# A change to a kernel

A Trainium2 kernel in raw Bass. Each change is traced through the code before it is run; then its result is given, and at the end why.

## The inputs

From the reference program:

~~~python
D_MODEL = 1024
BATCH = 1
SEQ = 1024
DEPTH = 1
DEC_BATCH = 8
DEC_SEQ = 8
PAST_LEN = 1024
PAGE_SIZE = 128
N_HEADS = 16
HEAD_DIM = 64
N_KV_HEADS = 4
GQA_GROUP = N_HEADS // N_KV_HEADS
WINDOW = 128
ATTN_BLOCK = WINDOW
Q_DIM = N_HEADS * HEAD_DIM
KV_DIM = N_KV_HEADS * HEAD_DIM
N_BUCKETS = 32
MAX_EXACT = N_BUCKETS // 2
MAX_DISTANCE = 128
D_CONV = D_MODEL
CONV_WIDTH = 31
N_GROUPS = 4
EXPERTS_PER_GROUP = 8
N_EXPERTS = N_GROUPS * EXPERTS_PER_GROUP
TOP_K = 2
D_EXPERT = 256
MOE_BLOCK = 128
EPS = 1e-6
IN_DIM = 2 * D_CONV + Q_DIM + 2 * KV_DIM + 2 * D_MODEL
SPLITS = [D_CONV, 2 * D_CONV, 2 * D_CONV + Q_DIM, 2 * D_CONV + Q_DIM + KV_DIM,
          2 * D_CONV + Q_DIM + 2 * KV_DIM, 2 * D_CONV + Q_DIM + 2 * KV_DIM + D_MODEL]
kernel_name = "hybrid_conformer_swa_hmoe_step"
_drawn_inputs = setup_inputs
def setup_inputs(seed: int = 0) -> dict:
    key = jax.random.key(seed)
    ks = jax.random.split(key, 28)
    def nrm(k, shape, scale):
        return jax.random.normal(k, shape, jnp.float32) * scale
    return {
        "x_prompt": nrm(ks[0], (BATCH, SEQ, D_MODEL), 1.0),
        "x_sample": nrm(ks[1], (DEC_BATCH, DEC_SEQ, D_MODEL), 1.0),
        "state_conv": nrm(ks[2], (DEC_BATCH, CONV_WIDTH - 1, D_CONV), 0.5),
        "cache_k": nrm(ks[3], (DEC_BATCH, WINDOW, N_KV_HEADS, HEAD_DIM), 1.0),
        "cache_v": nrm(ks[4], (DEC_BATCH, WINDOW, N_KV_HEADS, HEAD_DIM), 1.0),
        "norm_attn_g": 1.0 + nrm(ks[5], (D_MODEL,), 0.05),
        "w_in": nrm(ks[6], (D_MODEL, IN_DIM), D_MODEL ** -0.5),
        "q_norm_g": 1.0 + nrm(ks[7], (HEAD_DIM,), 0.05),
        "k_norm_g": 1.0 + nrm(ks[8], (HEAD_DIM,), 0.05),
        "rel_bias": nrm(ks[9], (N_BUCKETS, N_HEADS), 0.5),
        "attn_sinks": nrm(ks[10], (N_HEADS,), 0.5),
        "w_dw": nrm(ks[11], (CONV_WIDTH, D_CONV), CONV_WIDTH ** -0.5),
        "b_dw": nrm(ks[12], (D_CONV,), 0.02),
        "conv_ln_g": 1.0 + nrm(ks[13], (D_CONV,), 0.05),
        "conv_ln_b": nrm(ks[14], (D_CONV,), 0.02),
        "w_conv_out": nrm(ks[15], (D_CONV, D_MODEL), D_CONV ** -0.5),
        "b_conv_out": nrm(ks[16], (D_MODEL,), 0.02),
        "w_attn_out": nrm(ks[17], (Q_DIM, D_MODEL), Q_DIM ** -0.5),
        "w_out": nrm(ks[18], (D_MODEL, D_MODEL), D_MODEL ** -0.5),
        "norm_ffn_g": 1.0 + nrm(ks[19], (D_MODEL,), 0.05),
        "w_grp": nrm(ks[20], (D_MODEL, N_GROUPS), D_MODEL ** -0.5),
        "b_grp": nrm(ks[21], (N_GROUPS,), 0.01),
        "w_router": nrm(ks[22], (D_MODEL, N_EXPERTS), D_MODEL ** -0.5),
        "b_router": nrm(ks[23], (N_EXPERTS,), 0.01),
        "w_gate": nrm(ks[24], (N_EXPERTS, D_MODEL, D_EXPERT), D_MODEL ** -0.5),
        "w_up": nrm(ks[25], (N_EXPERTS, D_MODEL, D_EXPERT), D_MODEL ** -0.5),
        "w_down": nrm(ks[26], (N_EXPERTS, D_EXPERT, D_MODEL), D_EXPERT ** -0.5),
    }
def setup_inputs(seed=0):
    import zlib
    import numpy as np
    out = dict(_drawn_inputs(seed))
    spreads = {}
    factors = {'q_norm_g': 2.931,
     'attn_sinks': 7.774,
     'conv_ln_b': 3.376,
     'b_grp': 23.667,
     'b_router': 2.704}
    for name, (base, spread) in spreads.items():
        noise = np.random.default_rng([zlib.crc32(name.encode()), seed]).standard_normal(out[name].shape)
        drawn = base * np.exp(spread * noise) if base else spread * noise
        out[name] = jnp.asarray(drawn.astype(out[name].dtype))
    for name, factor in factors.items():
        out[name] = (out[name] * factor).astype(out[name].dtype)
    return out
~~~

## The kernel

This version passes the check below. Parts that the changes do not touch are left out, as marked.

~~~python
from contextlib import ExitStack
import numpy as np
import concourse.bass as bass
from concourse import mybir
F32 = mybir.dt.float32
F16 = mybir.dt.float16
I32 = mybir.dt.int32
U32 = mybir.dt.uint32
ALU = mybir.AluOpType
ACT = mybir.ActivationFunctionType
AX = mybir.AxisListType
ds = bass.ds
P = 128
D = 1024
KC = D // P
# ... lines 16 to 21 left out
THIRD = 364
TM = 3 * THIRD
# ... lines 24 to 26 left out
HD, NH, NKV = 64, 16, 4
# ... lines 28 to 38 left out
GLU_W = HIST + SEQ + NSEQ * SLEN
# ... lines 40 to 42 left out
NE = NG * EPG
DE = 256
# ... lines 45 to 52 left out
S_X, S_W, S_H = 64.0, 128.0, 32.0
UNSCALE = 1.0 / (S_X * S_W)
# ... lines 55 to 57 left out
def mm3(pe, out, stat, mov, start, stop):
    pe.matmul(out, stat[0], mov[0], start=start, stop=False)
    pe.matmul(out, stat[0], mov[1], start=False, stop=False)
    return pe.matmul(out, stat[1], mov[0], start=False, stop=stop)
# ... lines 62 to 67 left out
def attention_phase(nc, sem, g, A):
    with ExitStack() as c:
# ... lines 70 to 126 left out
        w_high, w_low, sum_done, mean_done, rstd_done, xg_done, xT_done, x_high, xT_free = (
            sem("n_" + n) for n in ("w_high", "w_low", "sum", "mean", "rstd", "xg", "xT", "high", "xT_free"))
# ... lines 129 to 150 left out
        head_rows = (slice(0, HD), slice(HD, P))
# ... lines 152 to 158 left out
        def _(sp):
# ... lines 160 to 168 left out
            sp.dma_start(g.ident[:], A["c_ident"]).then_inc(id_ld, 16)
# ... lines 170 to 250 left out
        def _(act):
# ... lines 252 to 256 left out
            def w_cut(k):
                act.wait_ge(w_ld[k % 4], 16 * (k // 4 + 1))
                act.activation(w_h[:, k], w_in[k % 4], ACT.Copy, scale=S_W).then_inc(w_high, 1)
            def x_turned(t):
                act.wait_ge(xT_done, t + 1)
                act.activation(g.xnT_h[:, :, t * P:(t + 1) * P], psT[:], ACT.Copy, scale=S_X).then_inc(x_high, 1)
            def early_piece(t, nb):
                act.wait_ge(proj_done, 3 * t + nb + 1)
                act.activation(qkv[:, t, nb * 512:(nb + 1) * 512], early_banks[3 * t + nb], ACT.Copy,
                               scale=UNSCALE).then_inc(proj_free, 1)
            def piece(t, nb):
                act.wait_ge(proj_done, 3 * t + nb + 1)
                act.activation(slot(qkv, t)[:, nb * 512:(nb + 1) * 512], psP[:], ACT.Copy,
                               scale=UNSCALE).then_inc(proj_free, 1)
# ... lines 271 to 275 left out
            def turned(dst, use):
                act.wait_ge(T_done, use + 1)
                act.activation(dst, psT[:], ACT.Copy, scale=S_X).then_inc(T_high, 1)
            def split_qkv(t):
                act.wait_ge(T_done, use_q(t) + 1)
                act.activation(qT_h[:], psT[:], ACT.Copy, scale=gq64[:, 0:1]).then_inc(T_high, 1)
                act.wait_ge(kT_done, t + 1)
                act.wait_ge(o_done, 4 * t)
                act.activation(kT_h[:, ds(t % 2, 1)].rearrange("p a k n -> p (a k) n"), psO[:], ACT.Copy,
                               scale=S_X).then_inc(kv_high, 1)
                act.activation(slot(v_h, t), slot(qkv, t)[:, D + KVW:QKVW], ACT.Copy, scale=S_X).then_inc(kv_high, 1)
# ... lines 287 to 328 left out
            def turned_p(t, grp, first):
# ... lines 330 to 333 left out
                act.activation(pT_h[:, grp % 2, 0:n], psT[:, 0:n], ACT.Copy, scale=S_X).then_inc(T_high, 1)
# ... lines 335 to 514 left out
        def _(pe):
# ... lines 516 to 520 left out
            def x_turn(t):
# ... lines 522 to 524 left out
                for k in range(KC):
                    last = pe.transpose(psT[:, k, :], xg[:, t % 2, k * P:(k + 1) * P], g.ident[:])
                last.then_inc(xT_done, 1)
            def early_pieces(t, pair, some=(0, 1, 2)):
                pe.wait_ge(w_low, 2 * pair + 2)
                for nb in some:
                    if t == 1 and pair == 0 and nb == 2:
                        pe.wait_ge(dist_done, 1)
                    cols = slice(nb * 512, (nb + 1) * 512)
                    for k in (2 * pair, 2 * pair + 1):
                        last = mm3(pe, early_banks[3 * t + nb], (g.xnT_h[:, k, t * P:(t + 1) * P], g.xnT_l[:, k, t * P:(t + 1) * P]),
                                   (w_h[:, k, cols], w_l[:, k, cols]), k == 0, k == KC - 1)
                    if pair == 3:
                        last.then_inc(proj_done, 1)
            def half_piece(t, nb, half):
                if half == 0:
                    pe.wait_ge(proj_free, 3 * t + nb)
                cols = slice(nb * 512, (nb + 1) * 512)
                for k in range(half * KC // 2, (half + 1) * KC // 2):
                    last = mm3(pe, psP[:], (g.xnT_h[:, k, ds(t * P, P)], g.xnT_l[:, k, ds(t * P, P)]),
                               (w_h[:, k, cols], w_l[:, k, cols]), k == 0, k == KC - 1)
                if half:
                    last.then_inc(proj_done, 1)
            def turn_qk(t):
                pe.wait_ge(T_free, use_q(t))
                pe.wait_ge(qn_done, 2 * t + 2)
                for k in range(KC):
                    last = pe.transpose(psT[:, k, :], qn[:, k * P:(k + 1) * P], g.ident[:])
# ... lines 553 to 555 left out
                for grp in range(NKV):
                    last = pe.transpose(psO[:, grp, :], k2[:, grp].rearrange("p a d -> p (a d)"), g.ident[:])
# ... lines 558 to 573 left out
            def turn_o(t):
                pe.wait_ge(T_free, use_o(t))
                pe.wait_ge(o_norm, 4 * t)
                for k in range(KC):
                    last = pe.transpose(psT[:, k, :], o_n[:, k * P:(k + 1) * P], g.ident[:])
                last.then_inc(T_done, 1)
            def turn_p(t, grp, first):
# ... lines 581 to 583 left out
                if first:
                    for r in range(GQ):
                        last = pe.transpose(psT[:, r, :], prob[:, s, r, P:], g.ident[:])
                else:
                    for r in range(GQ):
                        for own in range(2):
                            last = pe.transpose(psT[:, 2 * r + own, :], prob[:, s, r, own * P:(own + 1) * P],
                                                g.ident[:])
                last.then_inc(T_done, 1)
            def values(t, grp, first):
# ... lines 594 to 597 left out
                for r in range(GQ):
                    for own in range(1 if first else 0, 2):
                        tk = t if own else t - 1
                        j = place_of(r) if first else 2 * place_of(r) + own
                        last = mm3(pe, psO[:, r, 0:HD], (pT_h[:, grp % 2, j, :], pT_l[:, grp % 2, j, :]),
# ... lines 603 to 683 left out
            for k in range(KC):
                last = pe.transpose(psT[:, k, :], o_n[:, k * P:(k + 1) * P], g.ident[:])
            last.then_inc(T_done, 1)
def conv_phase(nc, sem, g, A):
    with ExitStack() as c:
# ... lines 689 to 697 left out
        th = region[:, 2 * GLU_W:2 * GLU_W + TM]
# ... lines 699 to 753 left out
        def sample_oT(buf, r):
            rows = slice((r % 2) * HD, (r % 2 + 1) * HD)
# ... lines 756 to 763 left out
        th_done, a_out, glu_done = sem("c_th"), sem("c_aout"), sem("c_glu")
# ... lines 765 to 878 left out
        def _(act):
            def cut(n, pos):
                act.wait_ge(w_ld, 16 * n + 16)
                act.activation(w_h[:, pos], slot32(n).rearrange("p (k m) -> p k m", k=KC), ACT.Copy,
                               scale=S_W).then_inc(w_high, 1)
            def glu_b(k):
                act.wait_ge(b_mm, k + 1)
                act.wait_ge(glu_done, 2 * k)
                act.activation(thirds(th), psb[:, :, 0:THIRD], ACT.Tanh, scale=0.5 * UNSCALE).then_inc(th_done, 1)
            def glu_a(k):
                act.wait_ge(a_mm, k + 1)
                act.activation(thirds(a_s), psa[:, :, 0:THIRD], ACT.Copy, scale=0.5 * UNSCALE).then_inc(a_out, 1)
            def first_taps(k, p):
# ... lines 892 to 900 left out
                act.activation(y_odd[:, p], glu[:, p, 1:1 + SEQ], ACT.Copy,
                               scale=taps[:, ds(k, 1), 1:2].rearrange("p a b -> p (a b)")).then_inc(odd_done, 1)
            def sample_taps(k, p):
# ... lines 904 to 907 left out
                for j in range(TAPS):
# ... lines 909 to 913 left out
                    else:
                        act.activation(out, seqs[:, :, j:j + DSEQ], ACT.Copy, scale=tap).then_inc(prod_done, 1)
            def gate_a_leaves(k):
                act.wait_ge(ga_mm, k + 1)
                act.wait_ge(ga_st, 16 * k)
                act.activation(thirds(gate[:]), psb[:, :, 0:THIRD], ACT.Tanh, scale=0.5 * UNSCALE).then_inc(ga_out, 1)
                act.wait_ge(ga_out, k + 1)
                act.dma_start(A["gates"][ds(k, 1)].rearrange("a p n -> (a p) n"), gate[:]).then_inc(ga_st, 16)
            def gate_b_leaves(i, bank):
                act.wait_ge(ex_mm, 2 * i + 1)
                act.wait_ge(v_st, 16 * i)
                act.activation(thirds(gate_b[:]), bank[:, :, 0:THIRD], ACT.Tanh, scale=0.5 * UNSCALE).then_inc(gb_out, 1)
# ... lines 926 to 928 left out
            def sample_operands():
                act.wait_ge(s_q_mm, 1)
                for a in range(2):
                    act.activation(s_qT_h[a * HD:(a + 1) * HD], ps_q[:, a], ACT.Copy,
                                   scale=g.gq64[0:HD, 0:1]).then_inc(s_q_high, 1)
                act.wait_ge(s_k_mm, 1)
                for a in range(2):
                    act.activation(s_kn_h[a * HD:(a + 1) * HD], ps_k[:, a], ACT.Copy, scale=S_X).then_inc(s_kn_high, 1)
                act.activation(s_kT_h, g.s_kT, ACT.Copy, scale=S_X).then_inc(s_kT_high, 1)
                cut(1, 1)
                act.activation(s_v_h, g.s_v, ACT.Copy, scale=S_X).then_inc(s_v_high, 1)
                for h in range(2):
                    act.activation(s_vn_h[:, h], g.v_s[HS * h:HS * h + HS, :], ACT.Copy, scale=S_X).then_inc(s_vn_high, 1)
# ... lines 942 to 948 left out
            def sample_probs():
                for bank in range(2):
                    act.wait_ge(s_pT_mm, bank + 1)
                    act.activation(s_pT_h[:, 4 * bank:4 * bank + 4], ps_t[:, bank], ACT.Copy, scale=S_X).then_inc(s_pT_high, 1)
            def sample_new_probs():
                for bank in range(2):
                    act.wait_ge(s_pn_mm, bank + 1)
                    act.activation(s_pn_h[:, 4 * bank:4 * bank + 4], ps_n[:, bank], ACT.Copy, scale=S_X).then_inc(s_pn_high, 1)
            def sample_out():
                act.wait_ge(s_oT_mm, 1)
                for r in range(GQ):
                    act.activation(sample_oT(g.oT_h, r), sample_oT_ps(r), ACT.Copy, scale=S_X).then_inc(s_oT_high, 1)
# ... lines 961 to 1011 left out
            act.activation(rstd[:, 0:SEQ].rearrange("p (s n) -> p s n", s=2), psm[:], ACT.Copy).then_inc(r_done, 1)
            act.activation(rstd[:, SEQ:TM], psb_rstd, ACT.Copy).then_inc(r_done, 1)
            def swish(k):
                act.wait_ge(z_done, k + 1)
                act.activation(slot(work, k), row(y, k), ACT.Tanh, scale=halves[:, 0, ds(k, 1)],
# ... lines 1017 to 1019 left out
            def swish_high(k):
                act.wait_ge(u_done, k + 1)
                act.activation(row(g.caT_h, k), row(y, k), ACT.Copy, scale=0.5 * S_X).then_inc(hi_done, 1)
# ... lines 1023 to 1039 left out
            def merged_out(j, s):
                n = 3 * j + s
                act.wait_ge(m_mm, n + 1)
                act.activation(m_conv[:, n % 2], m_banks[n % 4], ACT.Identity, scale=UNSCALE,
                               bias=m_bias[:, j:j + 1]).then_inc(m_out, 1)
            def merged_high(j, s):
                n = 3 * j + s
                act.wait_ge(m_done, n + 1)
                act.activation(g.mT_h[:, j, s * THIRD:(s + 1) * THIRD], m_sum[:, n % 2], ACT.Copy,
                               scale=0.5 * S_X).then_inc(m_hi, 1)
            def cut_out(j):
                act.wait_ge(m_o_ld, 16 * j + 16)
                act.activation(g.wo_h[:, j], o32, ACT.Copy, scale=S_W).then_inc(m_o_high, 1)
# ... lines 1053 to 1067 left out
        def _(dve):
# ... lines 1069 to 1082 left out
            def chunk(k, p):
                dve.wait_ge(th_done, k + 1)
                dve.wait_ge(a_out, k + 1)
                dve.wait_ge(hist_ld, 16 * k + 16)
                dve.scalar_tensor_tensor(glu[:, p, HIST:HIST + SEQ], th[:, 0:SEQ], 1.0, a_s[:, 0:SEQ],
                                         op0=ALU.add, op1=ALU.mult).then_inc(glu_done, 1)
                seqs = glu[:, p, HIST + SEQ:].rearrange("p (b n) -> p b n", b=NSEQ)
                dve.scalar_tensor_tensor(seqs[:, :, HIST:], th[:, SEQ:T].rearrange("p (b i) -> p b i", b=NSEQ), 1.0,
                                         a_s[:, SEQ:T].rearrange("p (b i) -> p b i", b=NSEQ),
                                         op0=ALU.add, op1=ALU.mult).then_inc(glu_done, 1)
            def sample_operands():
                for a in range(2):
                    rows = slice(a * HD, (a + 1) * HD)
# ... lines 1096 to 1099 left out
                for a in range(2):
                    rows = slice(a * HD, (a + 1) * HD)
# ... lines 1102 to 1137 left out
            def sample_probs():
                for bank in range(2):
                    dve.wait_ge(s_pT_high, bank + 1)
                    dve.scalar_tensor_tensor(s_pT_l[:, 4 * bank:4 * bank + 4], ps_t[:, bank], S_X,
                                             s_pT_h[:, 4 * bank:4 * bank + 4], op0=ALU.mult,
                                             op1=ALU.subtract).then_inc(s_pT_low, 1)
            def sample_new_probs():
                for bank in range(2):
                    dve.wait_ge(s_pn_high, bank + 1)
                    dve.scalar_tensor_tensor(s_pn_l[:, 4 * bank:4 * bank + 4], ps_n[:, bank], S_X,
                                             s_pn_h[:, 4 * bank:4 * bank + 4], op0=ALU.mult,
# ... lines 1149 to 1276 left out
            def merged_sum(j, s):
# ... lines 1278 to 1284 left out
                dve.scalar_tensor_tensor(m_sum[:, n % 2], gates[:, j % 2, 1, s * THIRD:(s + 1) * THIRD], UNSCALE,
# ... lines 1286 to 1305 left out
        def _(pe):
            def product(n, pos, out, done, by_col, some=(0, 1, 2)):
                pe.wait_ge(w_low, n + W32)
                for s in some:
                    cols = slice(s * THIRD, (s + 1) * THIRD)
                    for k in range(KC):
                        last = mm3(pe, out[:, s, 0:THIRD], (w_h[:, pos, k], w_l[:, pos, k]),
                                   (by_col[0][:, k, cols], by_col[1][:, k, cols]), k == 0, k == KC - 1)
# ... lines 1314 to 1316 left out
            def mean():
# ... lines 1318 to 1320 left out
                for n in range(2):
                    cols = slice(n * 512, (n + 1) * 512)
                    pe.matmul(psm[:, n], ones[:], y_sum[:, cols], start=True, stop=False)
                    pe.matmul(psm[:, n], ones[:], y[:, KC - 1, cols], start=False, stop=True)
# ... lines 1325 to 1332 left out
            def spread():
                pe.wait_ge(root_done, 1)
                pe.wait_ge(cent, 2 * KC)
                for t in range(NC):
                    n = min(P, TM - t * P)
                    out = psm[:, t // 4, t % 4 * P:t % 4 * P + P] if t < NC - 1 else psb_rstd
                    last = pe.matmul(out, token_rstd[:, t:t + 1].to_broadcast([P, P]), g.ident[:, 0:n], start=True, stop=True)
                last.then_inc(spread_mm, 1)
            def half(j):
                return slice(HD * (j // 2), HD * (j // 2) + HD)
            def sample_turn():
                for h in range(NH):
                    out = ps_q[:, h // 8].rearrange("d b (h i) -> d b h i", h=8)[:, :, h % 8]
                    last = pe.transpose(out, g.q_s[0:TS, h * HD:(h + 1) * HD], g.ident[0:TS, 0:TS])
                last.then_inc(s_q_mm, 1)
                for grp in range(NKV):
                    last = pe.transpose(ps_k[:, grp // 2, grp % 2], g.k_s[0:TS, grp * HD:(grp + 1) * HD], g.ident[0:TS, 0:TS])
                last.then_inc(s_k_mm, 1)
            def sample_scores():
# ... lines 1352 to 1354 left out
                for grp in range(NKV):
                    r, heads = half(grp), slice(32 * (grp % 2), 32 * (grp % 2) + 32)
                    if grp > 1:
                        pe.wait_ge(s_logit, 2 * (grp - 1))
                    for h in range(2):
                        out = ps_s[:, grp % 2, h]
                        for b4 in range(4):
                            b = 4 * h + b4
                            stat = tuple(q[r, b, heads] for q in (s_qT_h, s_qT_l))
                            mm3(pe, out[32 * b4:32 * b4 + 32, 0:WIN], stat,
                                (s_kT_h[r, (grp % 2) * NSEQ + b, :], s_kT_l[r, (grp % 2) * NSEQ + b, :]), True, True)
                            last = mm3(pe, out[32 * b4:32 * b4 + 32, WIN:SW], stat,
# ... lines 1367 to 1369 left out
            def sample_turn_probs():
                pe.wait_ge(s_exp, SU)
                for bank in range(2):
                    for i in range(4):
                        last = pe.transpose(ps_t[:, bank, i], s_p[:, 4 * bank + i, 0:WIN], g.ident[:])
                    last.then_inc(s_pT_mm, 1)
            def sample_turn_new():
                for bank in range(2):
                    pe.wait_ge(s_pT_low, bank + 1)
                    for i in range(4):
                        last = pe.transpose(ps_n[:, bank, i], s_p[:, 4 * bank + i, WIN:SW], g.ident[:])
                    last.then_inc(s_pn_mm, 1)
            def sample_values():
# ... lines 1383 to 1385 left out
                for u in range(SU):
                    grp, h = u // 2, u % 2
                    cols = slice(grp * HD, (grp + 1) * HD)
                    for b4 in range(4):
                        rows = slice(32 * b4, 32 * b4 + 32)
                        mm3(pe, ps_o[rows, u], (s_pT_h[:, u, rows], s_pT_l[:, u, rows]),
                            (s_v_h[:, 4 * h + b4, cols], s_v_l[:, 4 * h + b4, cols]), True, False)
                        last = mm3(pe, ps_o[rows, u], (s_pn_h[:, u, rows], s_pn_l[:, u, rows]),
                                   (s_vn_h[:, h, cols], s_vn_l[:, h, cols]), False, True)
                last.then_inc(s_o_mm, 1)
            def sample_turn_out():
                pe.wait_ge(s_o_norm, 1)
                for u in range(SU):
                    out = ps_oT[:, u // 4, :, HS * (u % 4):HS * (u % 4) + HS].rearrange("d r (b i) -> d b r i", i=DSEQ)
                    last = pe.transpose(out, s_on[:, u], g.ident[:])
                last.then_inc(s_oT_mm, 1)
            def keep_warm(n, bank, from_):
                for i in range(n):
                    pe.matmul(bank, from_[:, i % KC, 0:P], from_[:, i % KC, 0:512], start=True, stop=True)
            def first_chunk():
# ... lines 1406 to 1413 left out
                pe.wait_ge(th_done, 1)
# ... lines 1415 to 1421 left out
            def chunk(u, p, first=False):
# ... lines 1423 to 1431 left out
                pe.wait_ge(th_done, k + 1)
# ... lines 1433 to 1465 left out
            def merged(j, s):
# ... lines 1467 to 1474 left out
                cols = slice(s * THIRD, (s + 1) * THIRD)
                for k in range(KC):
                    if n == 0:
                        pe.wait_ge(lo_done, k + 1)
                    last = mm3(pe, m_banks[n % 4], (w_h[:, pos, k], w_l[:, pos, k]),
                               (g.caT_h[:, k, cols], g.caT_l[:, k, cols]), k == 0, k == KC - 1)
# ... lines 1481 to 1483 left out
                    merged(j, s)
            pe.wait_ge(v_out, 8)
            keep_warm(14, psa[:, 0], g.caT_h)
def ffn_phase(nc, sem, g, A):
    with ExitStack() as c:
        def sb(name, shape, dt):
            return c.enter_context(nc.sbuf_tensor(name, shape, dt))
        def ps(name, shape, dt):
            return c.enter_context(nc.psum_tensor(name, shape, dt))
        GU = 2 * DE
        HK = KC // 2
        W_GU, W_DN = KC * GU, 2 * D
        wo_h, wo_l = g.wo_h, g.wo_l
        xnT_f = g.xnT[:].rearrange("p a k n -> p (a k n)").bitcast(F32)
        big_f = g.big[:]
        gu32_a = sb("e_gu32", [P, 2, KC, GU], F32)
        d32_a = sb("e_d32", [P, 2, 2, D], F32)
        gu32 = [gu32_a[:, 0], gu32_a[:, 1]] + [s[:, 0:W_GU].rearrange("p (k n) -> p k n", k=KC) for s in (xnT_f, big_f)]
        d32 = [d32_a[:, 0], d32_a[:, 1]] + [s[:, W_GU:W_GU + W_DN].rearrange("p (k n) -> p k n", k=2)
                                            for s in (xnT_f, big_f)]
        gu = sb("e_gu", [P, 2, 2, KC, GU], F16)
        d = sb("e_d", [P, 2, 2, 2, D], F16)
# ... lines 1506 to 1512 stand in the diff
                            for a in range(2))
        xT = big_f[:, rest:rest + 2 * D].bitcast(F16).rearrange("p (b a k n) -> p b a k n", b=2, a=2, k=KC)
        xT_h, xT_l = xT[:, 0], xT[:, 1]
        pairs = big_f[:, rest + 2 * D:rest + 2 * D + 2 * NBLK].rearrange("p (b a) -> p b a", a=2)
        idx = sb("e_idx", [P, 2], U32)
        idx_y = sb("e_idx_y", [P, 2], U32)
        r_h = sb("o_r_h", [P, KC, RP], F16)
        r_l = sb("o_r_l", [P, KC, RP], F16)
        rb = sb("o_rb", [P, RP], F32)
        hn = sb("o_hn", [P, 2, D], F32)
        y_o = hn
        room = sb("o_room", [P, W_GU + W_DN], F32)
        gu32.append(room[:, 0:W_GU].rearrange("p (k n) -> p k n", k=KC))
        d32.append(room[:, W_GU:].rearrange("p (k n) -> p k n", k=2))
        x_in = room[:, 0:3 * D].rearrange("p (a n) -> p a n", a=3)
        gain = room[:, 3 * D:4 * D]
        hnT_f = room[:, 4 * D:5 * D]
        hnT = hnT_f.bitcast(F16).rearrange("p (a k n) -> p a k n", a=2, k=KC)
        hnT_h, hnT_l = hnT[:, 0], hnT[:, 1]
        small = room[:, 5 * D:]
        lg = small[:, 0:TT * RP].rearrange("p (t n) -> p t n", n=RP)
# ... lines 1534 to 1557 left out
        both = sb("r_both", [P, TT, NE], F16)
        prior = sb("r_prior", [P, 2, NE], F16)
        prior_f = sb("r_prior_f", [P, NE], F32)
        rank = sb("r_rank", [P, 2, TT], F32)
        rank_i = sb("r_rank_i", [P, 2, TT], I32)
        level = sb("r_level", [P, 2, TT], I32)
        base = sb("r_base", [P, 2, TT], F32)
        dest = sb("r_dest", [P, 2, TT], U32)
        pair = sb("r_pair", [P, 2, TT, 2], F32)
        below_T = sb("r_below_T", [P, TT], F32)
        table = sb("r_table", [P, NE], U32)
        part = sb("r_part", [P, NE], F32)
        in_slot = xnT_f[:, rest + 2 * D + 2 * DE:rest + 2 * D + 4 * DE].bitcast(F16).rearrange("p (k t n) -> p k t n", k=2, t=4)
        at_expert = upper[:].bitcast(F16).rearrange("p (k t n) -> p k t n", k=2, t=4)
        ctl = sb("r_ctl", [1, NBLK + NOV + 1], I32)
        r_h_f, r_l_f = (buf[:].rearrange("p k n -> p (k n)").bitcast(F32) for buf in (r_h, r_l))
        cnt = r_h_f[0:1, 0:5 * NE].rearrange("p (a n) -> p a n", a=5)
        cnt_i = r_l_f[0:1, 0:NE + 2].bitcast(I32)
        late = r_l_f[0:1, 2 * NE:2 * NE + 4 * NOV].rearrange("p (a n) -> p a n", a=4)
        cmp = hnT_f[0:1, 0:NOV * NE].rearrange("p (b n) -> p b n", b=NOV)
        psH = ps("o_psH", [P, 2, D], F32)
        psT = ps("o_psT", [P, KC, P], F32)
        psM = ps("o_psM", [P, 512], F32)
        psN = ps("o_psN", [P, 512], F32)
# ... lines 1582 to 1590 stand in the diff
        x_ld = (sem("o_x_ld0"), sem("o_x_ld1"), sem("o_x_ld2"))
        mm, h_done, sum_done, mean_done, rstd_done, hn_done, hn_st, h_st = (
            sem("o_" + n) for n in ("mm", "h", "sum", "mean", "rstd", "hn", "hn_st", "h_st"))
        T_done, T_high, T_low, l_mm, l_done, r_cut = (
            sem("o_" + n) for n in ("T", "T_high", "T_low", "l_mm", "l", "r_cut"))
        picked_done = sem("r_picked")
        in_slot_done, table_mm, table_done = sem("r_in_slot"), sem("r_table_mm"), sem("r_table_done")
        step, gexp, gexp_out, eexp, eexp_out, both_done, rank_mm, slots_done, toks, scat, ctl_done = (
            sem("r_" + n) for n in ("step", "gexp", "gexp_out", "eexp", "eexp_out", "both", "rank_mm", "slots", "toks",
                                    "scat", "ctl"))
        pairs_ld, late_ld, xg_zero, all_out = sem("e_pairs_ld"), sem("e_late_ld"), sem("e_xg_zero"), sem("e_all_out")
        gather_go, scatter_go = sem("e_gather_go"), sem("e_scatter_go")
        gu_ld = tuple((sem("e_gu_ld0" + n), sem("e_gu_ld1" + n)) for n in "abcdx")
        d_ld = tuple(sem("e_d_ld" + n) for n in "abcdx")
        xg_ld = (sem("e_xg_ld0"), sem("e_xg_ld1"))
# ... lines 1606 to 1614 stand in the diff
        ROUNDS = 5
        STATIC = 4 * ROUNDS + 8
        BATCHES = ((0, 4), (4, 7), (7, TT))
        PICKS = (1, 2, 4)
        MARKS = (1, 3, 6)
        def staged(b):
            if b < 7:
                return ((0, 16), (1, 16), (0, 32), (1, 32), (2, 16), (3, 16), (4, 16))[b]
            f = (b - 7) % 5
            return f, 16 * ((b - 7) // 5) + (48 if f < 2 else 32)
        def staged_up(q, v):
            return q + 1, 16 * v + (32 if q == 0 else 16)
        def staged_down(q, v):
            return q, 16 * v + (32 if q < 2 else 16)
        def token(b):
            return pairs.bitcast(U32)[:, ds(b, 1), 0]
        def weight(b):
            return pairs[:, ds(b, 1), 1]
        def rounds(eng):
            eng.wait_ge(ctl_done, 1)
            return eng.value_load(ctl[0:1, NBLK + NOV:NBLK + NOV + 1], min_val=6, max_val=6 + NOV // 2)
        @block.sync
        def _(sp):
# ... lines 1638 to 1645 left out
            def load_up(b, f, half, used=0):
                if used:
                    sp.wait_ge(gu_low[half], used)
                sp.dma_start(gu32[f][:, halves[half]], A[("w_gu0", "w_gu1")[half]][b].rearrange("p (k n) -> p k n", k=HK)
# ... lines 1650 to 1740 left out
        def _(pool):
# ... lines 1742 to 1757 left out
            def gather_static(b):
                if b > 1:
                    pool.wait_ge(xT_done, b - 1)
# ... lines 1761 to 1763 left out
            def scatter_static(b):
                pool.wait_ge(y_out, b + 1)
# ... lines 1766 to 1769 left out
            def gather(b, p, u):
# ... lines 1771 to 1773 left out
                pool.wait_ge(xT_done, b - 1)
# ... lines 1775 to 1778 left out
            def scatter(b, p, u):
# ... lines 1780 to 1782 left out
                pool.wait_ge(y_out, b + 1)
# ... lines 1784 to 1821 left out
        def _(act):
            def turned(t):
                act.wait_ge(T_done, t + 1)
                act.wait_ge(l_mm, t)
                act.activation(hnT_h, psT[:], ACT.Copy, scale=S_X).then_inc(T_high, 1)
            def squares(t):
                act.wait_ge(h_done, t + 1)
                act.wait_ge(mean_done, t)
                if t > 1:
                    act.wait_ge(hn_st, 16 * (t - 1))
                act.activation(hn[:, t % 2], x_in[:, t % 3], ACT.Square, accum_out=ss[:]).then_inc(sum_done, 1)
            def exps(n):
                a, b = BATCHES[n]
                act.wait_ge(gexp, PICKS[n])
                act.activation(gex[:, a:b], gex[:, a:b], ACT.Exp).then_inc(gexp_out, 1)
                act.wait_ge(eexp, PICKS[n])
                act.activation(ratio[:, a:b], ratio[:, a:b], ACT.Exp).then_inc(eexp_out, 1)
            def cut(load, p, half):
                f, need = load
                act.wait_ge(gu_ld[f][half], need)
                act.activation(gu_h[:, p, halves[half]], gu32[f][:, halves[half]], ACT.Copy,
                               scale=S_W).then_inc(gu_high[half], 1)
            def cut_down(load, p):
                f, need = load
                act.wait_ge(d_ld[f], need)
                act.activation(d_h[:, p], d32[f], ACT.Copy, scale=S_W).then_inc(d_high, 1)
            def rows(b, p):
# ... lines 1849 to 1865 stand in the diff
                    act.wait_ge(y_st[p], 16 * u)
# ... lines 1867 to 1872 stand in the diff
                rows(b + 2, p)
                hidden(b)
                cut(up, p, 1)
                if not first or p:
                    cut_down(down, 1 - p)
            act.wait_ge(r_ld, 16)
            act.activation(r_h[:], r32, ACT.Copy, scale=S_W).then_inc(r_cut, 1)
            for t in range(TT):
                if t:
                    turned(t - 1)
                squares(t)
                if t == TT - 1:
                    act.activation(xg.rearrange("p a (m n) -> p (a m) n", n=P), g.ident[:].unsqueeze(1).to_broadcast([P, 2 * KC, P]),
                                   ACT.Copy, scale=0.0).then_inc(xg_zero, 1)
                if t == 1:
                    cut(staged(0), 0, 0)
                    cut(staged(0), 0, 1)
                if t == 2:
                    cut_down(staged(0), 0)
                    cut(staged(1), 1, 0)
                if t == 3:
                    cut(staged(1), 1, 1)
# ... lines 1895 to 1924 left out
        def _(dve):
# ... lines 1926 to 1930 left out
            def residual(t):
                dve.wait_ge(mm, t + 1)
                dve.wait_ge(x_ld[t % 3], 16 * (t // 3 + 1))
                dve.scalar_tensor_tensor(x_in[:, t % 3], psH[:, t % 2], UNSCALE, x_in[:, t % 3], op0=ALU.mult,
# ... lines 1935 to 1945 left out
            def logits(t):
                dve.wait_ge(l_mm, t + 1)
                dve.scalar_tensor_tensor(lg[:, t], psL, UNSCALE, rb[:], op0=ALU.mult, op1=ALU.add).then_inc(l_done, 1)
# ... lines 1949 to 2004 left out
            def tokens(n):
                dve.wait_ge(table_mm, n + 1)
                if n == 0:
                    dve.tensor_scalar(part[:], psS, float(T), None, ALU.add).then_inc(table_done, 1)
                else:
                    dve.wait_ge(table_done, n)
                    dve.tensor_tensor(part[:] if n == 1 else table[:], psS, part[:], ALU.add).then_inc(table_done, 1)
            def shares(n):
# ... lines 2013 to 2020 left out
                dve.tensor_scalar(pair[:, 0, a:b, 1], den[:, 2, a:b], 1.0 / (S_H * S_W), None, ALU.mult)
                done(dve.scalar_tensor_tensor(pair[:, 1, a:b, 1], den[:, 2, a:b], 1.0 / (S_H * S_W), ratio[:, a:b],
# ... lines 2023 to 2069 left out
                done(dve.tensor_reduce(late[:, 1], cmp, AX.X, ALU.add))
                done(dve.tensor_tensor(late[:, 1], which, late[:, 1], ALU.subtract))
                done(dve.scalar_tensor_tensor(late[:, 1], late[:, 1], float(NE), late[:, 0], op0=ALU.mult, op1=ALU.add))
                done(dve.tensor_scalar(late[:, 1], late[:, 1], float(NE), float(NCOL - 1), ALU.add, ALU.min))
                done(dve.tensor_scalar(late[:, 0], late[:, 0], float(NE - 1), None, ALU.min))
                dve.tensor_copy(ctl[:, 0:NE], iota[0:1, 0:NE])
                for spare in range(2):
                    dve.tensor_copy(ctl[:, NE:NBLK].rearrange("p (b a) -> p b a", a=2)[:, :, spare], late[:, 0])
                dve.tensor_copy(ctl[:, NBLK:NBLK + NOV], late[:, 1])
                done(dve.tensor_scalar(cnt_i[:, NE:NE + 1], cnt[:, 1, NE - 1:NE], 13.0, None, ALU.add))
                dve.tensor_scalar(ctl[:, NBLK + NOV:], cnt_i[:, NE:NE + 1], 1, None, ALU.arith_shift_right).then_inc(ctl_done, 1)
            def low(b, load, p, half):
                dve.wait_ge(gu_high[half], b + 1)
                dve.scalar_tensor_tensor(gu_l[:, p, halves[half]], gu32[load[0]][:, halves[half]], S_W,
                                         gu_h[:, p, halves[half]], op0=ALU.mult,
                                         op1=ALU.subtract).then_inc(gu_low[half], 1)
            def low_down(b, load, p):
                dve.wait_ge(d_high, b + 1)
                dve.scalar_tensor_tensor(d_l[:, p], d32[load[0]], S_W, d_h[:, p], op0=ALU.mult,
                                         op1=ALU.subtract).then_inc(d_low, 1)
            def rows(b, p):
                dve.wait_ge(xT_high, b + 1)
# ... lines 2092 to 2109 stand in the diff
                low(b + 2, up, p, 0)
                rows(b + 2, p)
                hidden(b)
                low(b + 2, up, p, 1)
                if not first:
                    low_down(b + 1, down, 1 - p)
            dve.memset(one[:], 1.0)
            done(dve.memset(ones[:], 1.0))
            dve.wait_ge(r_cut, 1)
            dve.scalar_tensor_tensor(r_l[:], r32, S_W, r_h[:], op0=ALU.mult, op1=ALU.subtract).then_inc(r_cut, 1)
            dve.wait_ge(gain_ld, 16)
            dve.wait_ge(rb_ld, 16)
            dve.wait_ge(iota_ld, 16)
            dve.wait_ge(upper_ld, 16)
            done(dve.tensor_copy(upper_h[:], upper[:]))
            dve.wait_ge(toks, 1)
            done(dve.tensor_copy(below_T[:], pair[:].bitcast(U32)[:, 0, :, 0]))
            done(dve.tensor_scalar(below_T[:], below_T[:], -float(T), None, ALU.add))
            for t in range(TT):
                residual(t)
                if t:
                    turned(t - 1)
# ... lines 2132 to 2189 left out
        def _(pe):
            def quarter(t, i):
                cols = slice(i // 2 * 512, (i // 2 + 1) * 512)
                for k in range(i % 2 * HK, (i % 2 + 1) * HK):
                    last = mm3(pe, psH[:, t % 2, cols], (g.mT_h[:, k, t * P:(t + 1) * P], g.mT_l[:, k, t * P:(t + 1) * P]),
                               (wo_h[:, k, cols], wo_l[:, k, cols]), k == 0, k == KC - 1)
                if i == 3:
                    last.then_inc(mm, 1)
            def keep_warm(n):
                for i in range(n):
                    pe.matmul(psH[:, 1, 512:D], gu_h[:, 0, i % KC, 0:P], gu_h[:, 0, i % KC], start=True, stop=True)
            def turn_h(t):
                pe.wait_ge(hn_done, t + 1)
                pe.wait_ge(T_low, t)
                for k in range(KC):
                    last = pe.transpose(psT[:, k, :], hn[:, t % 2, k * P:(k + 1) * P], g.ident[:])
                last.then_inc(T_done, 1)
            def route(t):
                pe.wait_ge(T_low, t + 1)
                pe.wait_ge(l_done, t)
                for k in range(KC):
                    last = mm3(pe, psL, (hnT_h[:, k, :], hnT_l[:, k, :]), (r_h[:, k, :], r_l[:, k, :]), k == 0,
# ... lines 2212 to 2221 left out
                    last = pe.matmul(psR[:, t], upper_h[:], both[:, t], start=t == 0, stop=True)
                last.then_inc(rank_mm, 1)
            def totals():
                a, b = BATCHES[-1]
                pe.matmul(psC, ones[:], prior[:, 1], start=True, stop=False)
                for s in range(a, b):
                    last = pe.matmul(psC, ones[:], both[:, s], start=False, stop=s == b - 1)
                last.then_inc(rank_mm, 1)
            def place(n):
                a, b = BATCHES[n]
                pe.wait_ge(in_slot_done, n + 1)
                if n:
                    pe.wait_ge(table_done, n)
                for t in range(a, b):
                    rows = P if t < NT else TS
                    for k in range(2):
                        last = pe.matmul(psS, in_slot[0:rows, k, t - a], at_expert[0:rows, k, t % 4],
                                         start=t == a and k == 0, stop=t == b - 1 and k == 1)
                last.then_inc(table_mm, 1)
            def turn(b, p, u):
                pe.wait_ge(xg_ld[p], 16 * u + 16)
                pe.wait_ge(xT_low, b)
# ... lines 2244 to 2267 stand in the diff
                    pe.wait_ge(hT_low, b + 1)
                    pe.wait_ge(y_out, b)
                for n in part:
                    cols = slice(n * 512, (n + 1) * 512)
                    for k in range(2):
                        last = mm3(pe, psY[:, cols], (hT_h[:, k, :], hT_l[:, k, :]),
                                   (d_h[:, p, k, cols], d_l[:, p, k, cols]), k == 0, k == 1)
                if 1 in part:
                    last.then_inc(y_mm, 1)
            for t in range(TT):
                if t > 1:
                    pe.wait_ge(h_done, t - 1)
                quarter(t, 0)
                if t == 1:
                    pe.wait_ge(r_cut, 2)
                if t > 1:
                    route(t - 2)
                if t == 6:
                    pe.wait_ge(step, 2)
                    ranks(0)
                if t == 7:
                    place(0)
                quarter(t, 1)
                quarter(t, 2)
                if t:
                    turn_h(t - 1)
                quarter(t, 3)
            ranks(1)
            pe.wait_ge(h_done, TT - 1)
            keep_warm(9)
            route(TT - 2)
            keep_warm(8)
            turn_h(TT - 1)
            keep_warm(4)
            place(1)
            keep_warm(4)
            route(TT - 1)
            keep_warm(13)
            ranks(2)
            totals()
            keep_warm(6)
            place(2)
# ... lines 2310 to 2324 stand in the diff
                    b, p = 4 * v + i, i % 2
# ... lines 2326 to 2339 stand in the diff
    A = dict(arrays)
    A["dist_dram"] = nc.dram_tensor("dist_dram", [COPIES * NH, RW], F32).ap()
    A["gates"] = nc.dram_tensor("gates", [2 * KC, P, TM], F32).ap()
    A["hn_dram"] = nc.dram_tensor("hn_dram", [TP, D], F32).ap()
    A["pair_dram"] = nc.dram_tensor("pair_dram", [P * NCOL, 2], F32).ap()
    g = OnChip()
    with ExitStack() as c:
        def sb(name, shape, dt, ctx=c):
            return ctx.enter_context(nc.sbuf_tensor(name, shape, dt))
        held = []
        def sem(name):
            held.append(nc.alloc_semaphore(name=name))
            return held[-1]
        def phase_end():
            nc.clear_and_free_semaphores(list(held))
            held.clear()
            nc.all_engine_barrier()
        g.ident = sb("ident", [P, P], F32)
        g.neg_half = sb("neg_half", [P, NH + NKV], F32)
        big = g.big = sb("big", [P, KC * TP], F32)
        g.y = big[:, 0:KC * TM].rearrange("p (k n) -> p k n", k=KC)
        pair = big[:].bitcast(F16).rearrange("p (a k n) -> p a k n", a=2, k=KC)
# ... lines 2362 to 2400 left out
def layout(x_prompt, x_sample, state_conv, cache_k, cache_v, norm_attn_g, w_in, q_norm_g, k_norm_g, rel_bias,
# ... lines 2402 to 2417 left out
    gu = in_turn(np.concatenate([w_gate, w_up], 2).reshape(NE, KC, P, 2 * DE).transpose(0, 2, 1, 3))
# ... lines 2419 to 2462 left out
~~~

## The check

Each version is built for the chip and then run in the instruction-level simulator with its race detector on. The run must end, and the outputs must be finite and agree with the reference within bounds. A version can fail by a data race, a semaphore race, a deadlock, NaN or inf, wrong values, a read of memory that it has not written, or a refusal by the build. The simulator fills memory that was never written with NaN and refuses most reads of bytes that still belong to an earlier tile.

## Change 1, to the kernel above

~~~diff
--- before.py
+++ after.py
@@ -1506,7 +1506,7 @@
         gu_h, gu_l, d_h, d_l = gu[:, 0], gu[:, 1], d[:, 0], d[:, 1]
         rest = W_GU + W_DN
         xg = xnT_f[:, rest:rest + 2 * D].rearrange("p (a n) -> p a n", a=2)
-        th, sg, hid = (xnT_f[:, rest + 2 * D + i * DE:rest + 2 * D + (i + 1) * DE] for i in range(3))
+        sg, hid = (xnT_f[:, rest + 2 * D + i * DE:rest + 2 * D + (i + 1) * DE].rearrange("p (k n) -> p k n", k=2) for i in range(2))
         hT = xnT_f[:, rest + 2 * D + 3 * DE:rest + 2 * D + 4 * DE].bitcast(F16).rearrange("p (a k n) -> p a k n", a=2, k=2)
         hT_h, hT_l = hT[:, 0], hT[:, 1]
         lastT_h, lastT_l = (big_f[:, rest:rest + 2 * D].bitcast(F16).rearrange("p (b a k n) -> p b a k n", b=2, a=2, k=KC)[:, a, 0, 0:2]
@@ -1582,9 +1582,9 @@
         psR = psM[:, 0:TT * NE].rearrange("p (t n) -> p t n", n=NE)
         psC = psH[:, 1, 0:NE]
         psS = psM[:, TT * NE:(TT + 1) * NE]
-        psX = psN[:, 0:2 * P].rearrange("p (k n) -> p k n", k=2)
         psL = psN[:, 2 * P:2 * P + RP]
-        psG = psH[:, 0].rearrange("p (a n) -> p a n", a=2)
+        psG = [bank[:, 0:DE].rearrange("p (j n) -> p j n", j=2) for bank in (psH[:, 0, 0:512], psH[:, 0, 512:D])]
+        psU = [bank[:, 0:DE].rearrange("p (j n) -> p j n", j=2) for bank in (psM, psN)]
         psY = psH[:, 1]
         r_ld, rb_ld, gain_ld, iota_ld, upper_ld, unused_st = (
             sem("o_" + n) for n in ("r_ld", "rb_ld", "gain_ld", "iota_ld", "upper_ld", "unused_st"))
@@ -1606,9 +1606,9 @@
         y_st = (sem("e_y_st0"), sem("e_y_st1"))
         gu_high, gu_low = (sem("e_gu_high0"), sem("e_gu_high1")), (sem("e_gu_low0"), sem("e_gu_low1"))
         d_high, d_low = sem("e_d_high"), sem("e_d_low")
-        xT_done, xT_high, xT_low, gu_mm, th_done, sg_done, hid_done = (
-            sem("e_" + n) for n in ("xT", "xT_high", "xT_low", "gu_mm", "th", "sg", "hid"))
-        hT_done, hT_high, hT_low, y_mm, y_out = (sem("e_" + n) for n in ("hT", "hT_high", "hT_low", "y_mm", "y_out"))
+        xT_done, xT_high, xT_low, g_mm, gu_mm, sg_done, hid_done = (
+            sem("e_" + n) for n in ("xT", "xT_high", "xT_low", "g_mm", "gu_mm", "sg", "hid"))
+        hT_high, hT_low, y_mm, y_out = (sem("e_" + n) for n in ("hT_high", "hT_low", "y_mm", "y_out"))
         idx_done, idx_y_done = sem("e_idx"), sem("e_idx_y")
         block = c.enter_context(nc.Block())
         halves = (slice(0, HK), slice(HK, KC))
@@ -1849,17 +1849,17 @@
                 act.wait_ge(xT_done, b + 1)
                 act.activation(xT_h[:, p], psT[:], ACT.Copy, scale=S_X).then_inc(xT_high, 1)
             def gate(b, p):
-                act.wait_ge(gu_mm, b + 1)
-                act.wait_ge(sg_done, b)
-                act.activation(th, psG[:, p, 0:DE], ACT.Tanh, scale=0.5 * UNSCALE).then_inc(th_done, 1)
+                act.wait_ge(g_mm, b + 1)
+                act.wait_ge(hid_done, b)
+                act.activation(sg, psG[p], ACT.Silu, scale=UNSCALE).then_inc(sg_done, 1)
             def hidden(b):
-                act.wait_ge(hT_done, b + 1)
+                act.wait_ge(hid_done, b + 1)
                 act.wait_ge(y_mm, b)
-                act.activation(hT_h, psX, ACT.Copy, scale=0.5 * UNSCALE * UNSCALE * S_H).then_inc(hT_high, 1)
+                act.activation(hT_h, hid, ACT.Copy, scale=UNSCALE * S_H).then_inc(hT_high, 1)
             def last_hidden(b):
-                act.wait_ge(hT_done, b + 1)
+                act.wait_ge(hid_done, b + 1)
                 act.wait_ge(gu_mm, b)
-                act.activation(lastT_h, psX, ACT.Copy, scale=0.5 * UNSCALE * UNSCALE * S_H).then_inc(hT_high, 1)
+                act.activation(lastT_h, hid, ACT.Copy, scale=UNSCALE * S_H).then_inc(hT_high, 1)
             def result(b, p, u, first=False):
                 act.wait_ge(y_mm, b + 1)
                 if not first:
@@ -1867,6 +1867,7 @@
                 act.activation(y_o[:, p], psY, ACT.Copy, scale=weight(b)).then_inc(y_out, 1)
             def body(b, p, up, down, u, first=False):
                 gate(b, p)
+                act.wait_ge(gu_mm, b + 1)
                 cut(up, p, 0)
                 if not first or p:
                     result(b - 1, 1 - p, u if p else u - 1, first)
@@ -2092,18 +2093,17 @@
                 dve.scalar_tensor_tensor(xT_l[:, p], psT[:], S_X, xT_h[:, p], op0=ALU.mult,
                                          op1=ALU.subtract).then_inc(xT_low, 1)
             def gate(b, p):
-                dve.wait_ge(th_done, b + 1)
-                dve.scalar_tensor_tensor(sg, th, 1.0, psG[:, p, 0:DE], op0=ALU.add, op1=ALU.mult).then_inc(sg_done, 1)
                 dve.wait_ge(sg_done, b + 1)
-                dve.wait_ge(hT_done, b)
-                dve.tensor_tensor(hid, sg, psG[:, p, DE:GU], ALU.mult).then_inc(hid_done, 1)
+                dve.wait_ge(gu_mm, b + 1)
+                dve.wait_ge(hT_low, b)
+                dve.tensor_tensor(hid, sg, psU[p], ALU.mult).then_inc(hid_done, 1)
             def hidden(b):
                 dve.wait_ge(hT_high, b + 1)
-                dve.scalar_tensor_tensor(hT_l, psX, 0.5 * UNSCALE * UNSCALE * S_H, hT_h, op0=ALU.mult,
+                dve.scalar_tensor_tensor(hT_l, hid, UNSCALE * S_H, hT_h, op0=ALU.mult,
                                          op1=ALU.subtract).then_inc(hT_low, 1)
             def last_hidden(b):
                 dve.wait_ge(hT_high, b + 1)
-                dve.scalar_tensor_tensor(lastT_l, psX, 0.5 * UNSCALE * UNSCALE * S_H, lastT_h, op0=ALU.mult,
+                dve.scalar_tensor_tensor(lastT_l, hid, UNSCALE * S_H, lastT_h, op0=ALU.mult,
                                          op1=ALU.subtract).then_inc(hT_low, 1)
             def body(b, p, up, down, first=False):
                 gate(b, p)
@@ -2244,24 +2244,20 @@
                 for k in range(KC):
                     last = pe.transpose(psT[:, k, :], xg[:, p, k * P:(k + 1) * P], g.ident[:])
                 last.then_inc(xT_done, 1)
-            def gate_up(b, p, first=False, part=range(KC)):
+            def gate_up(b, p, first=False, part=range(4)):
                 if part[0] == 0:
                     pe.wait_ge(gu_low[0], b + 1)
                     pe.wait_ge(gu_low[1], b + 1)
                     pe.wait_ge(xT_low, b + 1)
                     if not first:
                         pe.wait_ge(hid_done, b - 1)
-                for k in part:
-                    last = mm3(pe, psG[:, p], (xT_h[:, p, k, :], xT_l[:, p, k, :]),
-                               (gu_h[:, p, k], gu_l[:, p, k]), k == 0, k == KC - 1)
-                if part[-1] == KC - 1:
-                    last.then_inc(gu_mm, 1)
-            def turn_hidden(b):
-                pe.wait_ge(hid_done, b + 1)
-                pe.wait_ge(hT_low, b)
-                for k in range(2):
-                    last = pe.transpose(psX[:, k, :], hid[:, k * P:(k + 1) * P], g.ident[:])
-                last.then_inc(hT_done, 1)
+                for j in part:
+                    cols = slice(j * P, (j + 1) * P)
+                    for k in range(KC):
+                        last = mm3(pe, (psG, psU)[j // 2][p][:, j % 2], (gu_h[:, p, k, cols], gu_l[:, p, k, cols]),
+                                   (xT_h[:, p, k, :], xT_l[:, p, k, :]), k == 0, k == KC - 1)
+                    if j % 2:
+                        last.then_inc((g_mm, gu_mm)[j // 2], 1)
             def down(b, p, part=(0, 1), hT_h=hT_h, hT_l=hT_l):
                 if 0 in part:
                     pe.wait_ge(d_low, b + 1)
@@ -2310,15 +2306,13 @@
             keep_warm(28)
             turn(0, 0, 0)
             keep_warm(8)
-            gate_up(0, 0, True, range(0, HK))
+            gate_up(0, 0, True, range(0, 2))
             turn(1, 1, 0)
-            gate_up(0, 0, True, range(HK, KC))
+            gate_up(0, 0, True, range(2, 4))
             turn(2, 0, 1)
-            turn_hidden(0)
             gate_up(1, 1, True)
             down(0, 0)
             turn(3, 1, 1)
-            turn_hidden(1)
             few = rounds(pe)
             with pe.Fori(0, few + 1) as v:
                 for i in range(2, 6):
@@ -2326,14 +2320,11 @@
                     gate_up(b, p)
                     down(b - 1, 1 - p)
                     turn(b + 2, p, 2 * v + i // 2 + 1)
-                    turn_hidden(b)
             b = 4 * few + 6
             gate_up(b, 0)
             down(b - 1, 1)
-            turn_hidden(b)
             gate_up(b + 1, 1)
             down(b, 0, (0,))
-            turn_hidden(b + 1)
             down(b, 0, (1,))
             down(b + 1, 1, hT_h=lastT_h, hT_l=lastT_l)
 def program(nc, arrays, debug=None):
~~~

### Trace

1. The hunks, in order.
 - `th, sg, hid` become `sg, hid`, each `[P, 2, 128]`, in `xnT_f` at `rest+2D` and `rest+2D+DE`.
 - `psX` goes. `psG` becomes two half-filled banks of `psH[:, 0]`, and `psU` takes the first 256 columns of `psM` and `psN`.
 - Semaphores `th_done` and `hT_done` go, and `g_mm` comes.
 - ACT `gate` becomes one Silu, and `hidden` and `last_hidden` read `hid`. `body` gains a `gu_mm` wait.
 - DVE `gate` becomes one product, and its low parts read `hid`.
 - PE `gate_up` swaps operands and runs over four column blocks. `turn_hidden` and its calls go, and the split of block 0 becomes (0,1) and (2,3).

2. SBUF ranges. `sg` covers 0..255 and `hid` 256..511 past `rest+2D`, where `th` and `sg` stood. `in_slot` begins at `+2*DE` = 512, so the new `hid` leaves that range, and `hT` at 768 is unmoved. No byte is newly claimed. The `k=2` split of 256 gives n = 128.

3. Do the operands fit the swapped product? The stationary is `gu_h[:, p, k, cols]`, 128 by 128, and the moving operand is `xT_h[:, p, k, :]`, 128 by 128 tokens. With `lhsT.T @ rhs` the output has hidden unit on partitions and token on the free axis. Block j = 0,1 is gate unit 128j+partition. Blocks 2,3 are up, since the host code concatenates `[w_gate, w_up]`. The three terms of `mm3` are high·high, high·low and low·high, symmetric under the swap. The old transpose put `hid[:, k*P:(k+1)*P]` at `psX[:, k, :]`, so index [unit, k, token] is exactly what `down` expects. Layout agrees.

4. Scale. The old value was (tanh(g/2)+1)·G·U·0.5·UNSCALE²·S_H, which is silu(g)·u·S_H. The new one is Silu(UNSCALE·G)·U, then times UNSCALE·S_H: the same. `S_H*S_W` is removed in `pair` as before. The Trainium skill's ScalarE page lists `Silu` among the functions; whether the build and simulator accept it rests on that.

5. PSUM accumulation. Two groups share one bank: j=0 runs its 24 matmuls to the end, then j=1 starts. The Trainium skill's PSUM page says a starting matmul clears the bits of the whole bank but not the data. Group j=0 is already complete, so its numbers stay. Output width is 128 columns, inside one bank.

6. Bank conflicts. `psG[0]`, `psG[1]`, `psM` and `psN` are four separate banks. During block b the Silu reads `psG[p]` after `g_mm` b+1, posted at j=1, while PE writes `psU[p]`. `gate_up(b+1)` writes the other pair. `gate_up(b+2)` waits `hid_done` b+1, meaning product b is done. That product waited `sg_done` b+1, so Silu b is done too. For b=2 the wait is 1, product 0: right. Blocks 0 and 1 skip the wait and have no earlier expert user.

7. Who else holds `psM` and `psN` at that moment? `psS` and `psR` lie in `psM` and are read by DVE in routing; `psL` in `psN` is read by `logits`. `gate_up(0)` waits `xT_low` 1, which follows `turn(0)`, which waits `xg_ld`, the gather of block 0. The gathered tokens come from the table that `tokens(2)` completes out of `psS`, and ranks from `psR` precede `in_slot`. The gather's own wait is left out. `rows(0)` on DVE also posts `xT_low` as part of the expert work. No printed read of `psR`, `psS` or `psL` falls later than this.

8. Slots of `sg`, `hid`, `hT`. ACT Silu b waits `hid_done` b, so product b-1 has read `sg`. DVE product b waits `hT_low` b, so the DVE low part of b-1 is done, and that one waited `hT_high` b, so ACT's read of `hid` is done. ACT `hidden(b)` waits `hid_done` b+1 and `y_mm` b, so `down(b-1)` has finished with `hT`. `hT_l` follows `hT_high`. All four edges are waits on completions. The product has one PSUM input, `psU[p]`; `sg` is in SBUF at the same partitions.

9. Waits lost with removed code. The old ACT `gate` waited `gu_mm`, which protected `gu_h[:, p]` from `cut` and `xT_h[:, p]` from `rows(b+2)`. `g_mm` would not, as blocks 2 and 3 still read both. The added `act.wait_ge(gu_mm, b + 1)` stands before `cut(up, p, 0)`, so it covers them. On DVE, `gate` itself waits `gu_mm` b+1 before `low` rewrites `gu_l`. `last_hidden(b)` still waits `gu_mm` b before it writes into the p=0 buffer of `xT`.

10. Semaphore counts at the start: part (0,1) posts `g_mm` once and part (2,3) posts `gu_mm` once, so both are 1 after block 0. The default `range(4)` posts each once. Within the second part `part[0]` is 2, so its waits are skipped, which the first part already met on the same in-order queue.

11. Progress, first trips. PE: `turn(0)`, half of block 0, `turn(1)`, the other half, `turn(2)`, `gate_up(1)`, `down(0)`, `turn(3)`. ACT body 0 needs `g_mm` 1, `gu_mm` 1, then `rows(2)` from `turn(2)`, which PE reaches without it. `hidden(0)` then frees `down(0)`, and body 1 takes `result(0)` and `rows(3)` from `turn(3)`. No cycle.

12. Middle trip b=6: `gate_up(6)` waits `hid_done` 5; `down(5)` waits `hT_low` 6 from body 5; `turn(8)` follows; ACT body 6 takes Silu 6, `result(5)`, `rows(8)`, `hidden(6)`. DVE product 6 waits `hT_low` 6, posted earlier on its own queue. It moves on.

13. Tail, with b = 4·few+6. Product b+1 now needs `hT_low` b+1, that is DVE `hidden(b)`; before it needed only `turn_hidden(b)`. Could the tail put `gate(b+1)` ahead of `hidden(b)` on DVE and so hang? Those lines are left out. On PE, `down(b, 0, (0,))` waits `hT_low` b+1 and formerly stood ahead of `turn_hidden(b+1)`, consistent with `hidden(b)` coming first. That order gives no cycle, and nothing printed shows the other.

14. Weighing. The riskiest new access is the up product in `psM`/`psN`, reused two blocks later. It is closed by `pe.wait_ge(hid_done, b - 1)` behind the DVE wait on `gu_mm`; the earlier routing readers lie behind the gather chain. The early `g_mm` signal is balanced by the added `gu_mm` wait. What remains is the unseen tail order and the acceptance of Silu. The forecast is that the version passes.

Verdict before the run: it passes the check (chance of passing: 79 in 100).

### Result

The version passed the check. It also gave the right result on a Trainium2 chip.

## Why change 1 passed

A near version failed with a data race:

~~~text
PsumBankConflict: PSUM bank conflict (core 0): Activation READ(o_psH) and the earlier PE WRITE(o_psH) both use PSUM bank 0, partitions 0-31, and nothing orders them: the earlier instruction is PE instruction #7498 and engine Activation is only synchronized with PE instructions through #7467.
Prior Instruction I-12308 :  PE Matmult out=[dt.float32@o_psH_set+384:[[2048, 128], [1, 128]]] in=[dt.float16@big_set+12544:[[18432, 128], [1, 128]], dt.float16@e_gu_set+1408:[[16384, 128], [1, 128]]] start_tensor_calc=False stop_tensor_calc=False tile_size=(128, 128) tile_position=(0, 0) 
[cut]
~~~

From that version to this one:

~~~diff
--- before.py
+++ after.py
@@ -1584,5 +1584,6 @@
         psS = psM[:, TT * NE:(TT + 1) * NE]
         psL = psN[:, 2 * P:2 * P + RP]
-        psG = psH[:, 0].rearrange("p (a j n) -> p a j n", a=2, j=4)
+        psG = [bank[:, 0:DE].rearrange("p (j n) -> p j n", j=2) for bank in (psH[:, 0, 0:512], psH[:, 0, 512:D])]
+        psU = [bank[:, 0:DE].rearrange("p (j n) -> p j n", j=2) for bank in (psM, psN)]
         psY = psH[:, 1]
         r_ld, rb_ld, gain_ld, iota_ld, upper_ld, unused_st = (
@@ -1851,5 +1852,5 @@
                 act.wait_ge(g_mm, b + 1)
                 act.wait_ge(hid_done, b)
-                act.activation(sg, psG[:, p, 0:2], ACT.Silu, scale=UNSCALE).then_inc(sg_done, 1)
+                act.activation(sg, psG[p], ACT.Silu, scale=UNSCALE).then_inc(sg_done, 1)
             def hidden(b):
                 act.wait_ge(hid_done, b + 1)
@@ -1867,4 +1868,5 @@
             def body(b, p, up, down, u, first=False):
                 gate(b, p)
+                act.wait_ge(gu_mm, b + 1)
                 cut(up, p, 0)
                 if not first or p:
@@ -2095,5 +2097,5 @@
                 dve.wait_ge(gu_mm, b + 1)
                 dve.wait_ge(hT_low, b)
-                dve.tensor_tensor(hid, sg, psG[:, p, 2:4], ALU.mult).then_inc(hid_done, 1)
+                dve.tensor_tensor(hid, sg, psU[p], ALU.mult).then_inc(hid_done, 1)
             def hidden(b):
                 dve.wait_ge(hT_high, b + 1)
@@ -2253,5 +2255,5 @@
                     cols = slice(j * P, (j + 1) * P)
                     for k in range(KC):
-                        last = mm3(pe, psG[:, p, j], (gu_h[:, p, k, cols], gu_l[:, p, k, cols]),
+                        last = mm3(pe, (psG, psU)[j // 2][p][:, j % 2], (gu_h[:, p, k, cols], gu_l[:, p, k, cols]),
                                    (xT_h[:, p, k, :], xT_l[:, p, k, :]), k == 0, k == KC - 1)
                     if j % 2:
~~~

The weak point is the early start of Silu. `gate_up` posts `g_mm` after column block j=1, and PE goes on to up blocks 2 and 3 (in block 0 after `turn(1)`) without waiting for the Silu, so ACT may read gate sums while PE writes up sums. Columns differ, but the Trainium skill's PSUM page says two engines collide on a bank and quadrant whatever the columns.

The near version had `psG = psH[:, 0].rearrange("p (a j n) -> p a j n", a=2, j=4)`: all four blocks of one `p` filled one 512-column bank. The message names an ACT read of `o_psH` against a PE write at `o_psH_set+384`, block j=3 of `p=0`. Its stationary, `e_gu_set+1408`, is k=2 of that block: 2·512+384. From #7467 to #7498 is 31 instructions: 24 for j=2 plus the first seven of j=3.

Here gate sums stay in two `psH` banks, and `psU` lies in `psM` and `psN`. The out operand `(psG, psU)[j // 2][p][:, j % 2]` switches banks at j=2. Bank reuse two blocks later waits on `hid_done`.

In the kernel before the change gate and up also shared a bank, but ACT waited `gu_mm`.

The added `act.wait_ge(gu_mm, b + 1)` covers `cut`, which overwrites `gu_h`. The near version lacked that line there; the message does not report that hazard.

The trace in hindsight. The forecast was right. Step 6 decided it: Silu reads `psG[p]` while PE writes `psU[p]`, in separate banks. Step 9 found the other needed line, the `gu_mm` wait before `cut(up, p, 0)`. 

Step 14 ranked reuse of `psM` and `psN` as riskiest, while the near failure was the bank shared within one block, which step 6 had already closed.

Step 7 leaned on the gather's left-out waits and step 13 on the left-out tail order. The passing check settles both for the simulator, and with the correct chip run it settles that `Silu` is accepted and accurate enough.

To carry over. When a completion signal is moved earlier so that one engine reads part of a product while TensorE writes the rest, check that the two parts lie in different PSUM banks, and that buffers the old, later signal protected still have a wait.
